# A change to a kernel

A Trainium2 kernel in raw Bass. Each change is traced through the code before it is run; then its result is given, and at the end why.

## The inputs

From the reference program:

~~~python
D_MODEL = 1024
BATCH = 1
SEQ = 512
DEPTH = 2
ATT_WIDTH = D_MODEL // 2
ATT_HEADS = 8
HEAD_DIM = ATT_WIDTH // ATT_HEADS
Q_BLOCK = 128
GMLP_WIDTH = D_MODEL // 4
GMLP_GROUPS = 4
GMLP_GROUP_DIM = GMLP_WIDTH // GMLP_GROUPS
CHUNK = 128
CONV_WIDTH = D_MODEL // 4
CONV_GROUPS = 4
CONV_K = 3
MIX_WIDTH = ATT_WIDTH + GMLP_WIDTH + CONV_WIDTH
SPLIT_SIZES = (ATT_WIDTH, ATT_WIDTH, ATT_WIDTH, ATT_HEADS,
               GMLP_WIDTH, GMLP_WIDTH,
               CONV_WIDTH, CONV_WIDTH, CONV_WIDTH)
IN_COLS = sum(SPLIT_SIZES)
PEER_HEADS = 8
N_KEYS = 128
N_EXPERTS = N_KEYS * N_KEYS
PEER_TOPK = 16
D_KEY = 256
D_HALF = D_KEY // 2
PEER_CHUNK = 128
EPS = 1e-6
kernel_name = "hybrid_fox_gmlp_conv_peer"
_drawn_inputs = setup_inputs
def setup_inputs(seed: int = 0) -> dict:
    key = jax.random.key(seed)
    ks = jax.random.split(key, 16)
    f32 = jnp.float32
    nrm = lambda k, shp: jax.random.normal(k, shp, dtype=f32)
    return {
        "x": nrm(ks[0], (BATCH, SEQ, D_MODEL)),
        "norm1_g": 1.0 + 0.05 * nrm(ks[1], (DEPTH, D_MODEL)),
        "w_in": nrm(ks[2], (DEPTH, D_MODEL, IN_COLS)) * D_MODEL ** -0.5,
        "b_forget": 3.0 + 0.5 * nrm(ks[3], (DEPTH, ATT_HEADS)),
        "sgu_norm_g": 1.0 + 0.05 * nrm(ks[4], (DEPTH, GMLP_WIDTH)),
        "w_spatial": nrm(ks[5], (DEPTH, GMLP_GROUPS, CHUNK, CHUNK)) * CHUNK ** -0.5,
        "b_spatial": 1.0 + 0.1 * nrm(ks[6], (DEPTH, GMLP_GROUPS, CHUNK)),
        "conv_w": nrm(ks[7], (DEPTH, CONV_K, CONV_WIDTH)) * CONV_K ** -0.5,
        "mix_norm_g": 1.0 + 0.05 * nrm(ks[8], (DEPTH, MIX_WIDTH)),
        "w_out": nrm(ks[9], (DEPTH, MIX_WIDTH, D_MODEL)) * MIX_WIDTH ** -0.5,
        "norm2_g": 1.0 + 0.05 * nrm(ks[10], (DEPTH, D_MODEL)),
        "w_query": nrm(ks[11], (DEPTH, D_MODEL, PEER_HEADS * D_KEY)) * D_MODEL ** -0.5,
        "sub_keys": nrm(ks[12], (DEPTH, 2, N_KEYS, D_HALF)) * D_HALF ** -0.5,
        "expert_u": nrm(ks[13], (DEPTH, N_EXPERTS, D_MODEL)) * D_MODEL ** -0.5,
        "expert_v": nrm(ks[14], (DEPTH, N_EXPERTS, D_MODEL)) * PEER_HEADS ** -0.5,
        "final_g": 1.0 + 0.05 * nrm(ks[15], (D_MODEL,)),
    }
def setup_inputs(seed=0):
    import zlib
    import numpy as np
    out = dict(_drawn_inputs(seed))
    spreads = {}
    factors = {}
    for name, (base, spread) in spreads.items():
        noise = np.random.default_rng([zlib.crc32(name.encode()), seed]).standard_normal(out[name].shape)
        drawn = base * np.exp(spread * noise) if base else spread * noise
        out[name] = __import__('jax').numpy.asarray(drawn.astype(out[name].dtype))
    for name, factor in factors.items():
        out[name] = (out[name] * factor).astype(out[name].dtype)
    return out
~~~

## The kernel

This version passes the check below. Parts that the changes do not touch are left out, as marked.

~~~python
from contextlib import ExitStack
import concourse.bass as bass
from concourse import mybir
ALU = mybir.AluOpType
ACT = mybir.ActivationFunctionType
AX = mybir.AxisListType
F32 = mybir.dt.float32
BF16 = mybir.dt.bfloat16
U32 = mybir.dt.uint32
P = 128
EPS = 1e-6
NEG = -3.0e38
MASKED = -1e30
SLAB = 512
NSLAB = 3
RING = 6
T_LAG, V_LAG, O_LAG, AT_LAG = 2, 3, 4, 5
DEEP = 3
NBUF = 8
GROUP = 2
BODY = 8
PARTS = 8
EARLY = 6
def trunk_kernel(nc, x_d, norm1_g, w_in, b_forget, sgu_g, w_spatial, b_spatial, conv_w, mix_g, w_out,
                 norm2_g, w_query, sub_keys, uv, final_g, out_d):
    L = norm1_g.shape[0]
    T, D = x_d.shape
    TILES = T // P
    DC = D // P
    H = b_forget.shape[1]
    AW = D // 2
    DH = AW // H
    GW = sgu_g.shape[1]
    GG = w_spatial.shape[2]
    GD = GW // GG
    CW = conv_w.shape[3] * P
    CC = CW // P
    AC = AW // P
    GC = GW // P
    KEYS = sub_keys.shape[3]
    NE = uv.shape[0] // L
    PH = w_query.shape[3] // 2 // P
    UNITS = 2 * PH
    K = 16
    SLOTS = PH * K
    HC = PH // 2
    CS = HC * K
    SCALE = float(DH) ** -0.5
    NQ = UNITS // (SLAB // P)
    LOOP = SLOTS // PARTS // BODY
    O_Q, O_K, O_V = 0, AW, 2 * AW
    O_F = 3 * AW
    O_G = O_F + H
    O_C = O_G + 2 * GW
    N_IN = 6
    N_OUT = D // SLAB
    SLABS = N_IN + N_OUT + NQ + 1
    S_F, S_C, S_G, S_V, S_Q, S_K, S_O = 0, 1, 2, 3, 4, 5, 6
    S_QY = S_O + N_OUT
    UN = TILES * H
    order = [("T1", i, f) for i in range(TILES) for f in range(2)]
# ... lines 62 to 68 left out
        order += [("P", s - T_LAG)] if T_LAG <= s < UN + T_LAG else []
        order += [("AT", (s - AT_LAG) // H)] if s >= AT_LAG and (s - AT_LAG) % H == H - 1 else []
    order += [(n, f, i) for f in range(N_OUT) for i in range(TILES) for n in ("OA", "OG", "OC")]
    order += [("T2", i, f) for i in range(TILES) for f in range(2)]
    for c in range(NQ):
        order += [("QA", c)] + ([("SA", c - 1)] if c else [])
    order += [("QB", 0), ("SA", NQ - 1)]
    for c in range(1, EARLY):
        order += [("QB", c), ("SB", c - 1)]
    order += [("SB", EARLY - 1)]
    def late(q):
        return range(EARLY + 2 * q, min(EARLY + 2 * q + 2, UNITS)) if q >= 0 else ()
    for q in range(PARTS):
        order += [("SB", c) for c in late(q - 2)] + [("QB", c) for c in late(q)]
    assert not late(PARTS - 3)
    place = {key: n for n, key in enumerate(order)}
    PER = len(order)
    def turn(l, *key):
        return l * PER + place[key]
    ctx = ExitStack()
    with ctx:
        def sb(name, shape, dt=F32):
            return ctx.enter_context(nc.sbuf_tensor(name, shape, dt))
        def sem(name):
            return ctx.enter_context(nc.semaphore(name))
        banks = [ctx.enter_context(nc.psum_tensor(f"bank{n}", [P, 512], F32)) for n in range(8)]
        x = sb("x", [P, TILES, D])
        h_nat = sb("h_nat", [P, TILES, D])
        wide = sb("wide", [P, TILES, DC, P])
        arena = sb("arena", [P, NBUF, 2 * D])
        slabs = [sb(f"slab{n}", [P, DC * SLAB]) for n in range(NSLAB)]
        scores = sb("scores", [P, TILES, UNITS, KEYS])
# ... lines 101 to 114 left out
        eidx = sb("eidx", [P, 2, SLOTS], U32)
# ... lines 116 to 122 left out
        flat = arena[:].rearrange("p a b -> p (a b)")
        def cut(region, at, shape):
            n = 1
            for s in shape:
                n *= s
            v = region[:, at:at + n]
            if len(shape) == 2:
                v = v.rearrange("p (a b) -> p a b", a=shape[0])
            return v, at + n
        at = 0
        qT, at = cut(flat, at, [AC, T])
        kT, at = cut(flat, at, [AC, T])
        v_nat, at = cut(flat, at, [TILES, AW])
        negF, at = cut(flat, at, [H, T])
        mixT, at = cut(flat, at, [DC, T])
        ug, at = cut(flat, at, [TILES, 2 * GW])
        TB = T - P
        qyA, _ = cut(gain[:], 0, [2, SLAB])
        sflat = scores[:].rearrange("p a b c -> p (a b c)")
        at = 0
        logit, at = cut(sflat, at, [DEEP, T])
        prob, at = cut(sflat, at, [DEEP, T])
        probT, at = cut(sflat, at, [2, T])
        o_att, at = cut(sflat, at, [2, AW])
        at = 0
        zpad, at = cut(sflat, at, [CC, T + 2])
        y_cv, at = cut(sflat, at, [CC, T])
        c_c, at = cut(sflat, at, [CC, T])
        vn, at = cut(sflat, at, [TILES, GW])
        zf, at = cut(sflat, at, [4, T])
        sgu_b, at = cut(sflat, at, [GW])
        wsp, at = cut(sflat, at, [GG, P])
        assert at <= TILES * UNITS * KEYS, at
        wflat = wide[:].rearrange("p a b c -> p (a b c)")
        qyB = [cut(region, n * TB, [TB])[0] for region in (gain[:], wflat) for n in range(2)]
        class Scratch:
            def __init__(self, region, at):
                self.cand, at = cut(region, at, [K * K])
                self.vals, at = cut(region, at, [2 * HC, K])
                kidx, at = cut(region, at, [2 * HC, K])
                self.top, at = cut(region, at, [HC, K])
                tidx, at = cut(region, at, [HC, K])
                tsel, at = cut(region, at, [CS])
                self.tself, at = cut(region, at, [CS])
                self.epart, at = cut(region, at, [2, CS])
                self.onehot, at = cut(region, max(at, UNITS // 2 * KEYS), [CS * K])
                assert at <= region.shape[1]
                self.kidx, self.tidx, self.tsel = kidx.bitcast(U32), tidx.bitcast(U32), tsel.bitcast(U32)
        first_scratch, later_scratch = Scratch(flat, 2 * AC * T), Scratch(sflat, 0)
        def scratch(t, c):
            return later_scratch if t or c else first_scratch
        def chunk_no(l, t, c):
            return 2 * (l * TILES + t) + c
        junk = wflat[:, 0:D]
        ss, ms, rstd = stat[:, 0:4], stat[:, 4:8], stat[:, 8:12]
        ssm = stat[:, 12:24]
        rm = stat[:, 24:36]
        rmax, nmax = stat[:, 84:87], stat[:, 87:90]
        rsum, rinv = stat[:, 90:93], stat[:, 93:96]
        gs, gr = stat[:, 44:60], stat[:, 60:76]
        dn = stat[:, 76:84]
        s_const = sem("const_loaded")
        s_layer = sem("layer_const_loaded")
        s_gain = sem("gain_loaded")
# ... lines 187 to 189 left out
        free = [sem(f"bank{n}_free") for n in range(RING)]
        s_vec = sem("vector_step")
        s_act = sem("scalar_step")
        s_sq = sem("square_summed")
        s_ms = sem("mean_square_ready")
        s_rms = sem("inverse_rms_ready")
        s_h = sem("h_ready")
# ... lines 197 to 207 left out
        s_oh = sem("head_out_ready")
        s_x = sem("x_mixed")
        s_sc = sem("exp_scores_ready")
        s_idx = sem("routing_ready")
        s_gexp = sem("gate_logits_ready")
        s_stage = sem("index_staged")
        s_land = [sem(f"slot_landed{n}") for n in range(NBUF)]
# ... lines 215 to 223 left out
        def wait_full(eng, l, *key):
            n = turn(l, *key)
            eng.wait_ge(full[n % RING], n // RING + 1)
            return banks[n % RING]
        def wait_free(eng, l, *key):
            n = turn(l, *key)
            if n >= RING:
                eng.wait_ge(free[n % RING], n // RING)
            return banks[n % RING]
        def is_full(ins, l, *key):
            ins.then_inc(full[turn(l, *key) % RING], 1)
        def is_free(ins, l, *key):
            ins.then_inc(free[turn(l, *key) % RING], 1)
        last_turn = [("CC", CC - 1), ("CB", CC - 1), ("G", TILES - 1), ("V", TILES - 1), ("Q", AC - 1), ("K", AC - 1)]
        last_turn += [("OC", f, TILES - 1) for f in range(N_OUT)]
        last_turn += [("QA", 0)] + [("QB", (f + 1) * (SLAB // P) - 1) for f in range(NQ)]
        rms_of_layer = [rstd, gr, rm, rstd]
        RMS = len(rms_of_layer)
        def acc_banks(t):
            return banks[6:8] if t % 2 == 0 else banks[4:6]
        def slab_no(l, s):
            return l * SLABS + s
        def slab_view(l, s, cols=SLAB):
            return slabs[slab_no(l, s) % NSLAB][:, 0:DC * cols].rearrange("p (c n) -> p c n", c=DC)
        def wait_slab(eng, l, s):
            n = slab_no(l, s)
            loads = sum(2 if m % SLABS == 0 else 1 for m in range(n % NSLAB, n + 1, NSLAB))
            eng.wait_ge(s_slab[n % NSLAB], 16 * loads)
        block = ctx.enter_context(nc.Block())
        @block.sync
        def _(sp):
            sp.dma_start(x[:], x_d.rearrange("(i p) d -> p i d", p=P)).then_inc(s_const, 16)
            for l in range(L):
                def parameters():
                    if l:
                        sp.wait_ge(s_xe, l * TILES)
                    sp.dma_start(gain[:], norm1_g[l:l + 1, :].broadcast_to([P, D])).then_inc(s_gain, 16)
                    sp.dma_start(sgu_b[:], sgu_g[l:l + 1, :].broadcast_to([P, GW])).then_inc(s_layer, 16)
                    sp.dma_start(wsp[:], w_spatial[l]).then_inc(s_layer, 16)
                    sp.dma_start(bsp[:], b_spatial[l]).then_inc(s_layer, 16)
                    sp.dma_start(mixg[:], mix_g[l]).then_inc(s_layer, 16)
                    sp.dma_start(cw[:], conv_w[l]).then_inc(s_layer, 16)
                    sp.dma_start(bf[:], b_forget[l].unsqueeze(1)).then_inc(s_layer, 16)
                    sp.dma_start(keysT[:], sub_keys[l]).then_inc(s_layer, 16)
# ... lines 268 to 302 left out
        def _(pool):
# ... lines 304 to 317 left out
            def inverse_roots(n, dst):
                pool.wait_ge(s_ms, n + 1)
                nc.gpsimd.tensor_tensor(dst, dst, neghalf[:, 0:dst.shape[1]], ALU.pow).then_inc(s_rms, 1)
            def gather_chunk(n0, t, c0):
                with pool.Fori(0, CS // BODY) as it:
                    for b in range(BODY):
                        j = b % NBUF
                        pool.wait_ge(s_used, it * BODY + (n0 + b + 1))
                        pool.nop(nofuse=True)
                        nc.gpsimd.tensor_copy(stage[:, j:j + 1],
                                              eidx[:, t % 2, bass.ds(it * BODY + (c0 + b), 1)])\
                          .then_inc(s_stage, 1)
                        pool.wait_ge(s_stage, it * BODY + (n0 + b + 1))
                        pool.nop(nofuse=True)
                        nc.gpsimd.indirect_dma_start(
                            arena[:, j, :], None, uv,
                            bass.IndirectOffsetOnAxis(ap=stage[:, j:j + 1], axis=0)).then_inc(s_land[j], 16)
            for l in range(L):
# ... lines 336 to 339 left out
                    inverse_roots(l * RMS + k, dst)
                for t in range(TILES):
                    n0 = (l * TILES + t) * SLOTS
                    for c in range(2):
                        pool.wait_ge(s_idx, chunk_no(l, t, c) + 1)
                        gather_chunk(n0 + c * CS, t, c * CS)
            inverse_roots(L * RMS, rstd)
        @block.scalar
        def _(act):
            steps = [0]
            def step(ins):
                steps[0] += 1
                ins.then_inc(s_act, 1)
                act.wait_ge(s_act, steps[0])
            def copy_out(dst, l, *key, scale=1.0):
                b = wait_full(act, l, *key)
                n = 1
                for s in dst.shape[1:]:
                    n *= s
                is_free(nc.scalar.activation(dst, b[0:dst.shape[0], 0:n].rearrange("p (a b) -> p a b", a=dst.shape[1])
                                             if len(dst.shape) == 3 else b[0:dst.shape[0], 0:n],
                                             ACT.Copy, scale=scale), l, *key)
            squared = [0]
            def square(src, total):
                if squared[0]:
                    act.wait_ge(s_sq, squared[0])
                squared[0] += 1
                nc.scalar.activation(junk[:, 0:src.shape[1]], src, ACT.Square, accum_out=total).then_inc(s_sq, 1)
            act.wait_ge(s_const, 16)
            for l in range(L):
# ... lines 370 to 393 left out
                for i in range(TILES):
                    act.wait_ge(s_og, l * TILES + i + 1)
                    square(ug[:, i, 0:GW], ssm[:, 4 + i:5 + i])
                for s in range(UN + O_LAG):
                    if s < UN:
                        d, W = s % DEEP, (s // H + 1) * P
                        act.wait_ge(s_nmax, l * UN + s + 1)
                        nc.scalar.activation(prob[:, d, 0:W], logit[:, d, 0:W], ACT.Exp, bias=nmax[:, d:d + 1],
                                             accum_out=rsum[:, d:d + 1]).then_inc(s_exp, 1)
# ... lines 403 to 405 left out
                    if s >= O_LAG and (s - O_LAG) % H == H - 1:
                        act.wait_ge(s_oh, l * UN + s - O_LAG + 1)
                        i = (s - O_LAG) // H
                        square(o_att[:, i % 2, :], ssm[:, i:i + 1])
                for i in range(TILES):
                    act.wait_ge(s_x, l * TILES + i + 1)
                    square(x[:, i, :], ss[:, i:i + 1])
                for i in range(TILES):
                    copy_out(wide[:, i, 0:DC // 2, :], l, "T2", i, 0)
                def gate_exp(t, c):
                    act.wait_ge(s_gexp, chunk_no(l, t, c) + 1)
                    top = scratch(t, c).top
                    nc.scalar.activation(top, top, ACT.Exp).then_inc(s_sc, 1)
                for c in range(NQ):
                    copy_out(qyA[:, c % 2, :], l, "QA", c)
                    if c >= 3:
                        copy_out(scores[:, 0, 4 * c - 4:4 * c, :], l, "SA", c - 1)
                copy_out(qyB[0], l, "QB", 0)
                copy_out(scores[:, 0, UNITS - 4:UNITS, :], l, "SA", NQ - 1)
                for c in range(1, EARLY):
                    copy_out(qyB[c % 4], l, "QB", c)
                    copy_out(scores[:, 1:TILES, c - 1, :], l, "SB", c - 1)
                copy_out(scores[:, 1:TILES, EARLY - 1, :], l, "SB", EARLY - 1)
                gate_exp(0, 0)
                for t in range(TILES):
                    for q in range(PARTS):
                        if t == 0:
                            for c in late(q - 1):
                                copy_out(qyB[c % 4], l, "QB", c)
                        if q == PARTS // 2 - 1:
                            gate_exp(t, 1)
                        if q == PARTS - 1 and t + 1 < TILES:
                            gate_exp(t + 1, 0)
                        if q % (PARTS // 2) == 0:
                            act.wait_ge(s_idx, chunk_no(l, t, q // (PARTS // 2)) + 1)
                        c0 = q * LOOP * BODY
                        n0 = (l * TILES + t) * SLOTS + c0
                        with act.Fori(0, LOOP) as it:
                            nc.scalar.activation(gstage[:], gate[:, t % 2, bass.ds(it * BODY + c0, BODY)], ACT.Copy)
                            for b in range(0, BODY, GROUP):
                                group = slice(b, b + GROUP)
                                done = n0 + b + GROUP
                                act.wait_ge(s_dot, it * BODY + done)
                                nc.scalar.activation(gelu[:, group], dots[:, group], ACT.Gelu_apprx_tanh)\
                                  .then_inc(s_ge, GROUP)
                                act.wait_ge(s_ge, it * BODY + done)
                                for k in range(b, b + GROUP):
                                    nc.scalar.activation(wts[:, k:k + 1], gelu[:, k:k + 1], ACT.Copy,
                                                         scale=gstage[:, k:k + 1]).then_inc(s_w, 1)
                                act.wait_ge(s_w, it * BODY + done)
                                for k in range(b, b + GROUP):
                                    act.wait_ge(s_used, it * BODY + (n0 + k + 1))
                                    nc.scalar.activation(diag[:, k % NBUF, :], ident[:], ACT.Copy,
                                                         scale=wts[:, k:k + 1]).then_inc(s_dg, 1)
            for i in range(TILES):
                act.wait_ge(s_xe, (L - 1) * TILES + i + 1)
                square(x[:, i, :], ss[:, i:i + 1])
        @block.vector
        def _(dve):
            V = nc.vector
            steps = [0]
            squares = [0]
            def step(ins):
                steps[0] += 1
                ins.then_inc(s_vec, 1)
                dve.wait_ge(s_vec, steps[0])
            def copy_out(dst, l, *key):
                b = wait_full(dve, l, *key)
                n = 1
                for s in dst.shape[1:]:
                    n *= s
                src = b[:, 0:n].rearrange("p (a b) -> p a b", a=dst.shape[1]) if len(dst.shape) == 3 else b[:, 0:n]
                is_free(V.tensor_copy(dst, src), l, *key)
            roots = [0]
            def mean_square(dst, src, width):
                return V.tensor_scalar(dst, src, 1.0 / width, EPS, ALU.mult, ALU.add)
            def wait_roots(ins):
                ins.then_inc(s_ms, 1)
                roots[0] += 1
                dve.wait_ge(s_rms, roots[0])
            def norm_scales():
                squares[0] += TILES
                dve.wait_ge(s_sq, squares[0])
                wait_roots(mean_square(rstd, ss, D))
            def norm(i):
                return V.scalar_tensor_tensor(out=h_nat[:, i, :], in0=x[:, i, :], scalar=rstd[:, i:i + 1],
                                              in1=gain[:], op0=ALU.mult, op1=ALU.mult)
            def topk_head(l, t, h):
                w, k = scratch(t, h // HC), h % HC
                if t < 2:
                    for key in (("SA", 2 * h // 4),) if t == 0 else (("SB", 2 * h), ("SB", 2 * h + 1)):
                        n = turn(l, *key)
                        dve.wait_ge(free[n % RING], n // RING + 1)
                for half in range(2):
                    s, v, n = scores[:, t, 2 * h + half, :], w.vals[:, 2 * k + half, :], w.kidx[:, 2 * k + half, :]
                    step(V.max(v[:, 0:8], s))
                    V.max_index(n[:, 0:8], v[:, 0:8], s)
                    step(V.match_replace(s, v[:, 0:8], s, NEG))
                    step(V.max(v[:, 8:16], s))
                    step(V.max_index(n[:, 8:16], v[:, 8:16], s))
                s, v, n = w.cand, w.top[:, k, :], w.tidx[:, k, :]
                step(V.tensor_tensor(s.rearrange("p (a b) -> p a b", a=K),
                                     w.vals[:, 2 * k, :].unsqueeze(2).broadcast_to([P, K, K]),
                                     w.vals[:, 2 * k + 1, :].unsqueeze(1).broadcast_to([P, K, K]), ALU.add))
                step(V.max(v[:, 0:8], s))
                V.max_index(n[:, 0:8], v[:, 0:8], s)
                step(V.match_replace(s, v[:, 0:8], s, NEG))
                step(V.max(v[:, 8:16], s))
                step(V.max_index(n[:, 8:16], v[:, 8:16], s))
            def expert_numbers(l, t, c):
                w = scratch(t, c)
                step(V.tensor_copy(dn[:, 0:HC], w.top[:, :, 0]))
                V.tensor_tensor(w.top, w.top, dn[:, 0:HC].unsqueeze(2).broadcast_to([P, HC, K]),
                                ALU.subtract).then_inc(s_gexp, 1)
                places = w.tidx.rearrange("p h k -> p (h k)")
                oh = w.onehot.rearrange("p (a b) -> p a b", b=K)
                oh4 = w.onehot.rearrange("p (h a b) -> p h a b", h=HC, b=K)
                for half in range(2):
                    if half == 0:
                        step(V.tensor_scalar(w.tsel, places, 4, None, ALU.logical_shift_right))
                    else:
                        step(V.tensor_scalar(w.tsel, places, 15, None, ALU.bitwise_and))
                    V.tensor_copy(w.tself, w.tsel)
                    ep = w.epart[:, half, :]
                    ep3 = ep.rearrange("p (h k) -> p h k", h=HC)
                    step(V.tensor_copy(ep3, w.kidx.rearrange("p (h f) k -> p h f k", f=2)[:, :, half, :]))
                    step(V.tensor_tensor(oh, iota[:].unsqueeze(1).broadcast_to([P, CS, K]),
                                         w.tself.unsqueeze(2).broadcast_to([P, CS, K]), ALU.is_equal))
                    step(V.tensor_tensor(oh4, oh4, ep3.unsqueeze(2).broadcast_to([P, HC, K, K]), ALU.mult))
                    step(V.tensor_reduce(ep, oh, AX.X, ALU.add))
                step(V.scalar_tensor_tensor(out=w.epart[:, 0, :], in0=w.epart[:, 0, :], scalar=float(KEYS),
                                            in1=w.epart[:, 1, :], op0=ALU.mult, op1=ALU.add))
                step(V.tensor_scalar(w.epart[:, 0, :], w.epart[:, 0, :], float(l * NE), None, ALU.add))
                step(V.tensor_copy(eidx[:, t % 2, c * CS:(c + 1) * CS], w.epart[:, 0, :]))
            def gates(l, t, c):
                w = scratch(t, c)
                dve.wait_ge(s_sc, chunk_no(l, t, c) + 1)
                step(V.tensor_reduce(dn[:, 0:HC], w.top, AX.X, ALU.add))
                step(V.reciprocal(dn[:, 0:HC], dn[:, 0:HC]))
                V.tensor_tensor(gate[:, t % 2, c * CS:(c + 1) * CS].rearrange("p (h k) -> p h k", h=HC), w.top,
                                dn[:, 0:HC].unsqueeze(2).broadcast_to([P, HC, K]), ALU.mult).then_inc(s_idx, 1)
            def routing_part(l, t, q):
                t, c = (t, 1) if q < PARTS // 2 else (t + 1, 0)
                if t < TILES:
                    for k in ((0,), (1,), (2, 3), ())[q % 4]:
                        topk_head(l, t, c * HC + k)
                    if q % 4 == 3:
                        expert_numbers(l, t, c)
                        gates(l, t, c)
            def add_experts(l, t):
                dve.wait_ge(s_acc, l * TILES + t + 1)
                for f in range(2):
                    xs = x[:, t, f * 512:(f + 1) * 512]
                    ins = V.tensor_tensor(xs, acc_banks(t)[f][:], xs, ALU.add)
                ins.then_inc(s_xe, 1)
            dve.wait_ge(s_const, 16)
            for l in range(L):
                dve.wait_ge(s_gain, 16 * (2 * l + 1))
                dve.wait_ge(s_layer, 16 * 7 * (l + 1))
                norm_scales()
                for i in range(TILES):
                    norm(i).then_inc(s_h, 1)
                    if i:
                        copy_out(wide[:, i - 1, DC // 2:DC, :], l, "T1", i - 1, 1)
# ... lines 570 to 635 left out
                is_free(V.tensor_copy(ssm[:, 8:8 + TILES], b[:, 0:TILES]), l, "CS")
# ... lines 637 to 645 left out
                for s in range(UN + AT_LAG):
                    if s < UN:
# ... lines 648 to 654 left out
                        n = turn(l, "S", s)
                        dve.wait_ge(free[n % RING], n // RING + 1)
                        V.tensor_scalar(nmax[:, d:d + 1], rmax[:, d:d + 1], -1.0, None, ALU.mult).then_inc(s_nmax, 1)
                    if O_LAG <= s < UN + O_LAG:
                        w = s - O_LAG
                        i, h = w // H, w % H
                        dve.wait_ge(s_pv, l * UN + w + 1)
                        if w >= 2 * H and h == 0:
                            dve.wait_ge(s_sq, squares[0] + TILES + (i - 2) + 1)
                        V.tensor_scalar(o_att[:, i % 2, h * DH:(h + 1) * DH], banks[6 + w % 2][:, 0:DH],
                                        rinv[:, w % DEEP:w % DEEP + 1], None, ALU.mult).then_inc(s_oh, 1)
                    if T_LAG <= s < UN + T_LAG:
                        w = s - T_LAG
# ... lines 668 to 673 left out
                                                b[:].rearrange("p (c n) -> p c n", c=AC),
                                                mixg[:, 0:AC].unsqueeze(2).broadcast_to([P, AC, P]), ALU.mult),
                                l, "AT", i)
                squares[0] += 2 * TILES
                dve.wait_ge(s_sq, squares[0])
                n = turn(l, "CS")
                dve.wait_ge(free[n % RING], n // RING + 1)
                step(mean_square(rm[:, 0:4], ssm[:, 0:4], AW))
                step(mean_square(rm[:, 4:8], ssm[:, 4:8], GW))
                wait_roots(mean_square(rm[:, 8:12], ssm[:, 8:12], CW))
                for f in range(N_OUT):
                    for i in range(TILES):
                        xs = x[:, i, f * SLAB:(f + 1) * SLAB]
                        for k, key in enumerate(("OA", "OG", "OC")):
# ... lines 688 to 691 left out
                            n = turn(l, key, f, i)
                            dve.wait_ge(free[n % RING], n // RING + 1)
                        if f == N_OUT - 1:
                            dve.nop().then_inc(s_x, 1)
                dve.wait_ge(s_gain, 16 * (2 * l + 2))
                norm_scales()
                for i in range(TILES):
                    norm(i).then_inc(s_h, 1)
                    if i:
                        copy_out(wide[:, i - 1, DC // 2:DC, :], l, "T2", i - 1, 1)
                copy_out(wide[:, TILES - 1, DC // 2:DC, :], l, "T2", TILES - 1, 1)
                for c in range(2):
                    copy_out(scores[:, 0, 4 * c:4 * c + 4, :], l, "SA", c)
                    for k in ((0,), (1, 2, 3))[c]:
                        topk_head(l, 0, k)
                expert_numbers(l, 0, 0)
                gates(l, 0, 0)
                for t in range(TILES):
                    for q in range(PARTS):
                        n0 = (l * TILES + t) * SLOTS + q * LOOP * BODY
                        if t == 0:
                            for c in late(q - 3):
                                copy_out(scores[:, 1:TILES, c, :], l, "SB", c)
                        routing_part(l, t, q)
                        with dve.Fori(0, LOOP) as it:
# ... lines 717 to 726 left out
                dve.wait_ge(s_xe, (l + 1) * TILES)
            dve.wait_ge(s_gain, 16 * (2 * L + 1))
            norm_scales()
            for i in range(TILES):
                norm(i).then_inc(s_out, 1)
        @block.tensor
        def _(pe):
            def mm(out, lhsT, rhs, start, stop):
                return nc.tensor.matmul(out, lhsT, rhs, start=start, stop=stop)
            def transposes(l, i, name, f):
                b = wait_free(pe, l, name, i, f)
                for c in range(DC // 2):
                    col = (f * (DC // 2) + c) * P
                    ins = nc.tensor.transpose(b[:, c * P:(c + 1) * P], h_nat[:, i, col:col + P], ident[:])
                is_full(ins, l, name, i, f)
            def feature_major(l, s, cols, c0, m, *key):
                b = wait_free(pe, l, *key)
                w = slab_view(l, s, cols)
                for c in range(DC):
                    ins = mm(b[0:m, :], w[:, c, c0:c0 + m], wide[:, :, c, :], c == 0, c == DC - 1)
                is_full(ins, l, *key)
            def token_major(l, s, i, *key):
                b = wait_free(pe, l, *key)
                w = slab_view(l, s)
                for c in range(DC):
                    ins = mm(b[:], wide[:, i, c, :], w[:, c, :], c == 0, c == DC - 1)
                is_full(ins, l, *key)
            def zeros(bank, opens):
                for c in range(4):
                    ins = mm(bank[:, c * P:(c + 1) * P], ident16[:], zero16[:], opens and c == 0,
                             not opens and c == 3)
                return ins
            def in_sbuf(l, *key):
                n = turn(l, *key)
                pe.wait_ge(free[n % RING], n // RING + 1)
            pe.wait_ge(s_setup, 9)
            pe.nop().then_inc(s_used, NBUF)
            for l in range(L):
# ... lines 765 to 818 left out
                for s in range(UN + AT_LAG):
                    if s < UN:
                        i, h = s // H, s % H
                        W = (i + 1) * P
# ... lines 823 to 861 left out
                            for c in range(lo, hi):
                                ins = mm(b[:], mixT[:, c, i * P:(i + 1) * P], w[:, c, :], c == lo, c == hi - 1)
                            is_full(ins, l, key, f, i)
                for i in range(TILES):
                    pe.wait_ge(s_h, (2 * l + 1) * TILES + i + 1)
                    for f in range(2):
                        transposes(l, i, "T2", f)
                for i in range(TILES):
                    for f in range(2):
                        in_sbuf(l, "T2", i, f)
                per = SLAB // P
                def first_queries(c):
                    wait_slab(pe, l, S_QY + c)
                    b = wait_free(pe, l, "QA", c)
                    w = slab_view(l, S_QY + c)
                    for u in range(per):
                        for k in range(DC):
                            ins = mm(b[:, u * P:(u + 1) * P], w[:, k, u * P:(u + 1) * P], wide[:, 0, k, :],
                                     k == 0, k == DC - 1)
                    is_full(ins, l, "QA", c)
                def first_scores(c):
                    in_sbuf(l, "QA", c)
                    b = wait_free(pe, l, "SA", c)
                    for u in range(per):
                        ins = mm(b[:, u * KEYS:(u + 1) * KEYS], qyA[:, c % 2, u * P:(u + 1) * P], keysT[:, u % 2, :],
                                 True, True)
                    is_full(ins, l, "SA", c)
                def unit_queries(c):
                    s = S_QY + 1 + c // per
                    if c % per == 0:
                        wait_slab(pe, l, s)
                    b = wait_free(pe, l, "QB", c)
                    w = slab_view(l, s)
                    for k in range(DC):
                        ins = mm(b[:, 0:TB], w[:, k, (c % per) * P:(c % per + 1) * P], wide[:, 1:TILES, k, :],
                                 k == 0, k == DC - 1)
                    is_full(ins, l, "QB", c)
                def unit_scores(c):
                    in_sbuf(l, "QB", c)
                    b = wait_free(pe, l, "SB", c)
                    for i in range(TILES - 1):
                        ins = mm(b[:, i * KEYS:(i + 1) * KEYS], qyB[c % 4][:, i * P:(i + 1) * P], keysT[:, c % 2, :],
                                 True, True)
                    is_full(ins, l, "SB", c)
                for c in range(NQ):
                    first_queries(c)
                    if c:
                        first_scores(c - 1)
                unit_queries(0)
                first_scores(NQ - 1)
                for c in range(1, EARLY):
# ... lines 913 to 915 left out
                for t in range(TILES):
# ... lines 917 to 923 left out
                        zeros(acc[f], True)
                    for q in range(PARTS):
                        if t == 0:
                            for c in late(q - 2):
                                unit_scores(c)
                            for c in late(q):
                                unit_queries(c)
                        n0 = (l * TILES + t) * SLOTS + q * LOOP * BODY
                        with pe.Fori(0, LOOP) as it:
                            for b in range(BODY):
                                j = b % NBUF
# ... lines 935 to 943 left out
def kernel(x, norm1_g, w_in, b_forget, sgu_norm_g, w_spatial, b_spatial, conv_w, mix_norm_g, w_out,
# ... lines 945 to 948 left out
    def chunked(w):
        l, d, n = w.shape
        return w.reshape(l, d // P, P, n).transpose(0, 2, 1, 3)
    L, D = norm1_g.shape
# ... lines 953 to 971 left out
    for name, a in arrays.items():
        a = np.ascontiguousarray(a)
        fed[f"in_{name}"] = a
        args.append(nc.dram_tensor(f"in_{name}", a.shape, mybir.dt.from_np(a.dtype), kind="ExternalInput").ap())
    out = nc.dram_tensor("out_0", arrays["x"].shape, F32, kind="ExternalOutput").ap()
# ... lines 977 to 980 left out
~~~

## The check

Each version is built for the chip and then run in the instruction-level simulator with its race detector on. The run must end, and the outputs must be finite and agree with the reference within bounds. A version can fail by a data race, a semaphore race, a deadlock, NaN or inf, wrong values, a read of memory that it has not written, or a refusal by the build. The simulator fills memory that was never written with NaN and refuses most reads of bytes that still belong to an earlier tile. The race detector takes semaphore waits and drains, with what follows from them, as order. Queue order serves between TensorE's matmuls and transposes, except in the row-tile case below; on another engine it does not order a compute instruction's write after an earlier compute instruction's read, whatever the distance. It also counts as data races, when nothing orders them, two engines on one PSUM bank and 32-partition quadrant, reads included; two matmuls from different row tiles of one tiling mode into one bank and quadrant; and two Pool instructions in which different Q7 cores both read or both write the same 16 partitions, the cores being counted from each operand's start partition. A wait on an engine's compute instruction covers its earlier compute instructions. Most reads of SBUF or PSUM bytes last written under another tensor's name are refused, padding included.

## Change 1, to the kernel above

~~~diff
--- before.py
+++ after.py
@@ -20,7 +20,7 @@
 GROUP = 2
 BODY = 8
 PARTS = 8
-EARLY = 6
+EARLY = 4
 def trunk_kernel(nc, x_d, norm1_g, w_in, b_forget, sgu_g, w_spatial, b_spatial, conv_w, mix_g, w_out,
                  norm2_g, w_query, sub_keys, uv, final_g, out_d):
     L = norm1_g.shape[0]
@@ -43,7 +43,9 @@
     UNITS = 2 * PH
     K = 16
     SLOTS = PH * K
-    HC = PH // 2
+    HC = 2
+    CHUNKS = PH // HC
+    PC = PARTS // CHUNKS
     CS = HC * K
     SCALE = float(DH) ** -0.5
     NQ = UNITS // (SLAB // P)
@@ -69,18 +71,20 @@
         order += [("P", s - T_LAG)] if T_LAG <= s < UN + T_LAG else []
         order += [("AT", (s - AT_LAG) // H)] if s >= AT_LAG and (s - AT_LAG) % H == H - 1 else []
     order += [(n, f, i) for f in range(N_OUT) for i in range(TILES) for n in ("OA", "OG", "OC")]
-    order += [("T2", i, f) for i in range(TILES) for f in range(2)]
-    for c in range(NQ):
-        order += [("QA", c)] + ([("SA", c - 1)] if c else [])
+    order += [("T2", i, f) for i in range(2) for f in range(2)] + [("QA", 0)]
+    order += [("T2", i, f) for i in range(2, TILES) for f in range(2)] + [("SA", 0), ("QA", 1)]
+    for c in range(2, NQ):
+        order += [("QA", c), ("SA", c - 1)]
     order += [("QB", 0), ("SA", NQ - 1)]
     for c in range(1, EARLY):
         order += [("QB", c), ("SB", c - 1)]
     order += [("SB", EARLY - 1)]
     def late(q):
-        return range(EARLY + 2 * q, min(EARLY + 2 * q + 2, UNITS)) if q >= 0 else ()
+        first = EARLY + 2 * (q - 1)
+        return range(first, min(first + 2, UNITS)) if q >= 1 else ()
     for q in range(PARTS):
-        order += [("SB", c) for c in late(q - 2)] + [("QB", c) for c in late(q)]
-    assert not late(PARTS - 3)
+        order += [("QB", c) for c in late(q)] + [("SB", c) for c in late(q - 1)]
+    assert not late(PARTS - 1)
     place = {key: n for n, key in enumerate(order)}
     PER = len(order)
     def turn(l, *key):
@@ -156,23 +160,30 @@
         wflat = wide[:].rearrange("p a b c -> p (a b c)")
         qyB = [cut(region, n * TB, [TB])[0] for region in (gain[:], wflat) for n in range(2)]
         class Scratch:
-            def __init__(self, region, at):
-                self.cand, at = cut(region, at, [K * K])
+            def __init__(self, small, cand, onehot):
+                region, at = small
                 self.vals, at = cut(region, at, [2 * HC, K])
                 kidx, at = cut(region, at, [2 * HC, K])
                 self.top, at = cut(region, at, [HC, K])
                 tidx, at = cut(region, at, [HC, K])
                 tsel, at = cut(region, at, [CS])
                 self.tself, at = cut(region, at, [CS])
-                self.epart, at = cut(region, at, [2, CS])
-                self.onehot, at = cut(region, max(at, UNITS // 2 * KEYS), [CS * K])
-                assert at <= region.shape[1]
+                self.epart, self.end = cut(region, at, [2, CS])
+                self.cand, _ = cut(*cand, [K * K])
+                self.onehot, _ = cut(*onehot, [CS * K])
                 self.kidx, self.tidx, self.tsel = kidx.bitcast(U32), tidx.bitcast(U32), tsel.bitcast(U32)
-        first_scratch, later_scratch = Scratch(flat, 2 * AC * T), Scratch(sflat, 0)
+        free_at = 2 * AC * T
+        first_scratch = Scratch((sflat, (2 * UNITS - 4) * KEYS), (flat, free_at), (flat, free_at + K * K))
+        later_scratch = Scratch((sflat, 0), (wflat, 2 * TB), (sflat, 2 * HC * KEYS))
+        assert first_scratch.end <= 2 * UNITS * KEYS and later_scratch.end <= 2 * HC * KEYS
+        assert CS * K <= 2 * HC * KEYS and 2 * TB + K * K <= D
         def scratch(t, c):
             return later_scratch if t or c else first_scratch
+        def next_chunk(t, q):
+            c = q // PC + 1
+            return (t, c) if c < CHUNKS else (t + 1, 0)
         def chunk_no(l, t, c):
-            return 2 * (l * TILES + t) + c
+            return CHUNKS * (l * TILES + t) + c
         junk = wflat[:, 0:D]
         ss, ms, rstd = stat[:, 0:4], stat[:, 4:8], stat[:, 8:12]
         ssm = stat[:, 12:24]
@@ -208,7 +219,8 @@
         s_oh = sem("head_out_ready")
         s_x = sem("x_mixed")
         s_sc = sem("exp_scores_ready")
-        s_idx = sem("routing_ready")
+        s_idx = sem("expert_numbers_ready")
+        s_gates = sem("gates_ready")
         s_gexp = sem("gate_logits_ready")
         s_stage = sem("index_staged")
         s_land = [sem(f"slot_landed{n}") for n in range(NBUF)]
@@ -237,7 +249,7 @@
         last_turn = [("CC", CC - 1), ("CB", CC - 1), ("G", TILES - 1), ("V", TILES - 1), ("Q", AC - 1), ("K", AC - 1)]
         last_turn += [("OC", f, TILES - 1) for f in range(N_OUT)]
         last_turn += [("QA", 0)] + [("QB", (f + 1) * (SLAB // P) - 1) for f in range(NQ)]
-        rms_of_layer = [rstd, gr, rm, rstd]
+        rms_of_layer = [rstd, gr, rm] + [rstd[:, i:i + 1] for i in range(TILES)]
         RMS = len(rms_of_layer)
         def acc_banks(t):
             return banks[6:8] if t % 2 == 0 else banks[4:6]
@@ -340,7 +352,7 @@
                     inverse_roots(l * RMS + k, dst)
                 for t in range(TILES):
                     n0 = (l * TILES + t) * SLOTS
-                    for c in range(2):
+                    for c in range(CHUNKS):
                         pool.wait_ge(s_idx, chunk_no(l, t, c) + 1)
                         gather_chunk(n0 + c * CS, t, c * CS)
             inverse_roots(L * RMS, rstd)
@@ -410,34 +422,38 @@
                 for i in range(TILES):
                     act.wait_ge(s_x, l * TILES + i + 1)
                     square(x[:, i, :], ss[:, i:i + 1])
-                for i in range(TILES):
-                    copy_out(wide[:, i, 0:DC // 2, :], l, "T2", i, 0)
                 def gate_exp(t, c):
                     act.wait_ge(s_gexp, chunk_no(l, t, c) + 1)
                     top = scratch(t, c).top
                     nc.scalar.activation(top, top, ACT.Exp).then_inc(s_sc, 1)
-                for c in range(NQ):
+                act.wait_ge(s_sq, squared[0])
+                for i in range(2):
+                    copy_out(wide[:, i, 0:DC // 2, :], l, "T2", i, 0)
+                act.wait_ge(s_h, (2 * l + 2) * TILES)
+                copy_out(qyA[:, 0, :], l, "QA", 0)
+                for i in range(2, TILES):
+                    copy_out(wide[:, i, 0:DC // 2, :], l, "T2", i, 0)
+                for c in range(1, NQ):
                     copy_out(qyA[:, c % 2, :], l, "QA", c)
-                    if c >= 3:
+                    if c >= 2:
                         copy_out(scores[:, 0, 4 * c - 4:4 * c, :], l, "SA", c - 1)
+                    if c == 2:
+                        gate_exp(0, 0)
                 copy_out(qyB[0], l, "QB", 0)
                 copy_out(scores[:, 0, UNITS - 4:UNITS, :], l, "SA", NQ - 1)
                 for c in range(1, EARLY):
                     copy_out(qyB[c % 4], l, "QB", c)
                     copy_out(scores[:, 1:TILES, c - 1, :], l, "SB", c - 1)
                 copy_out(scores[:, 1:TILES, EARLY - 1, :], l, "SB", EARLY - 1)
-                gate_exp(0, 0)
                 for t in range(TILES):
                     for q in range(PARTS):
                         if t == 0:
                             for c in late(q - 1):
                                 copy_out(qyB[c % 4], l, "QB", c)
-                        if q == PARTS // 2 - 1:
-                            gate_exp(t, 1)
-                        if q == PARTS - 1 and t + 1 < TILES:
-                            gate_exp(t + 1, 0)
-                        if q % (PARTS // 2) == 0:
-                            act.wait_ge(s_idx, chunk_no(l, t, q // (PARTS // 2)) + 1)
+                        if q % PC == PC - 1 and chunk_no(0, t, q // PC) + 1 < CHUNKS * TILES:
+                            gate_exp(*next_chunk(t, q))
+                        if q % PC == 0:
+                            act.wait_ge(s_gates, chunk_no(l, t, q // PC) + 1)
                         c0 = q * LOOP * BODY
                         n0 = (l * TILES + t) * SLOTS + c0
                         with act.Fori(0, LOOP) as it:
@@ -536,20 +552,21 @@
                 step(V.scalar_tensor_tensor(out=w.epart[:, 0, :], in0=w.epart[:, 0, :], scalar=float(KEYS),
                                             in1=w.epart[:, 1, :], op0=ALU.mult, op1=ALU.add))
                 step(V.tensor_scalar(w.epart[:, 0, :], w.epart[:, 0, :], float(l * NE), None, ALU.add))
-                step(V.tensor_copy(eidx[:, t % 2, c * CS:(c + 1) * CS], w.epart[:, 0, :]))
+                V.tensor_copy(eidx[:, t % 2, c * CS:(c + 1) * CS], w.epart[:, 0, :]).then_inc(s_idx, 1)
+                dve.wait_ge(s_idx, chunk_no(l, t, c) + 1)
             def gates(l, t, c):
                 w = scratch(t, c)
                 dve.wait_ge(s_sc, chunk_no(l, t, c) + 1)
                 step(V.tensor_reduce(dn[:, 0:HC], w.top, AX.X, ALU.add))
                 step(V.reciprocal(dn[:, 0:HC], dn[:, 0:HC]))
                 V.tensor_tensor(gate[:, t % 2, c * CS:(c + 1) * CS].rearrange("p (h k) -> p h k", h=HC), w.top,
-                                dn[:, 0:HC].unsqueeze(2).broadcast_to([P, HC, K]), ALU.mult).then_inc(s_idx, 1)
+                                dn[:, 0:HC].unsqueeze(2).broadcast_to([P, HC, K]), ALU.mult).then_inc(s_gates, 1)
             def routing_part(l, t, q):
-                t, c = (t, 1) if q < PARTS // 2 else (t + 1, 0)
+                t, c = next_chunk(t, q)
                 if t < TILES:
-                    for k in ((0,), (1,), (2, 3), ())[q % 4]:
+                    for k in range(q % PC * HC // PC, (q % PC + 1) * HC // PC):
                         topk_head(l, t, c * HC + k)
-                    if q % 4 == 3:
+                    if q % PC == PC - 1:
                         expert_numbers(l, t, c)
                         gates(l, t, c)
             def add_experts(l, t):
@@ -674,6 +691,15 @@
                                                 b[:].rearrange("p (c n) -> p c n", c=AC),
                                                 mixg[:, 0:AC].unsqueeze(2).broadcast_to([P, AC, P]), ALU.mult),
                                 l, "AT", i)
+                def mean_square_2(i):
+                    dve.wait_ge(s_sq, squares[0] + i + 1)
+                    mean_square(rstd[:, i:i + 1], ss[:, i:i + 1], D).then_inc(s_ms, 1)
+                def norm_2(i):
+                    if i == 0:
+                        dve.wait_ge(s_gain, 16 * (2 * l + 2))
+                    roots[0] += 1
+                    dve.wait_ge(s_rms, roots[0])
+                    norm(i).then_inc(s_h, 1)
                 squares[0] += 2 * TILES
                 dve.wait_ge(s_sq, squares[0])
                 n = turn(l, "CS")
@@ -693,24 +719,29 @@
                             dve.wait_ge(free[n % RING], n // RING + 1)
                         if f == N_OUT - 1:
                             dve.nop().then_inc(s_x, 1)
-                dve.wait_ge(s_gain, 16 * (2 * l + 2))
-                norm_scales()
-                for i in range(TILES):
-                    norm(i).then_inc(s_h, 1)
-                    if i:
-                        copy_out(wide[:, i - 1, DC // 2:DC, :], l, "T2", i - 1, 1)
-                copy_out(wide[:, TILES - 1, DC // 2:DC, :], l, "T2", TILES - 1, 1)
-                for c in range(2):
-                    copy_out(scores[:, 0, 4 * c:4 * c + 4, :], l, "SA", c)
-                    for k in ((0,), (1, 2, 3))[c]:
-                        topk_head(l, 0, k)
+                            if i >= 2:
+                                norm_2(i - 2)
+                            if i >= 1:
+                                mean_square_2(i - 1)
+                norm_2(TILES - 2)
+                mean_square_2(TILES - 1)
+                copy_out(wide[:, 0, DC // 2:DC, :], l, "T2", 0, 1)
+                norm_2(TILES - 1)
+                for i in range(1, TILES):
+                    copy_out(wide[:, i, DC // 2:DC, :], l, "T2", i, 1)
+                copy_out(scores[:, 0, 0:4, :], l, "SA", 0)
+                for k in range(HC):
+                    topk_head(l, 0, k)
                 expert_numbers(l, 0, 0)
                 gates(l, 0, 0)
+                n = turn(l, "SA", NQ - 1)
+                dve.wait_ge(free[n % RING], n // RING + 1)
+                squares[0] += TILES
                 for t in range(TILES):
                     for q in range(PARTS):
                         n0 = (l * TILES + t) * SLOTS + q * LOOP * BODY
-                        if t == 0:
-                            for c in late(q - 3):
+                        if t * PARTS + q <= PARTS:
+                            for c in late(t * PARTS + q - 2):
                                 copy_out(scores[:, 1:TILES, c, :], l, "SB", c)
                         routing_part(l, t, q)
                         with dve.Fori(0, LOOP) as it:
@@ -862,13 +893,10 @@
                             for c in range(lo, hi):
                                 ins = mm(b[:], mixT[:, c, i * P:(i + 1) * P], w[:, c, :], c == lo, c == hi - 1)
                             is_full(ins, l, key, f, i)
-                for i in range(TILES):
+                def activations(i):
                     pe.wait_ge(s_h, (2 * l + 1) * TILES + i + 1)
                     for f in range(2):
                         transposes(l, i, "T2", f)
-                for i in range(TILES):
-                    for f in range(2):
-                        in_sbuf(l, "T2", i, f)
                 per = SLAB // P
                 def first_queries(c):
                     wait_slab(pe, l, S_QY + c)
@@ -903,10 +931,21 @@
                         ins = mm(b[:, i * KEYS:(i + 1) * KEYS], qyB[c % 4][:, i * P:(i + 1) * P], keysT[:, c % 2, :],
                                  True, True)
                     is_full(ins, l, "SB", c)
-                for c in range(NQ):
+                for i in range(2):
+                    activations(i)
+                for f in range(2):
+                    in_sbuf(l, "T2", 0, f)
+                first_queries(0)
+                for i in range(2, TILES):
+                    activations(i)
+                first_scores(0)
+                first_queries(1)
+                for c in range(2, NQ):
                     first_queries(c)
-                    if c:
-                        first_scores(c - 1)
+                    first_scores(c - 1)
+                for i in range(1, TILES):
+                    for f in range(2):
+                        in_sbuf(l, "T2", i, f)
                 unit_queries(0)
                 first_scores(NQ - 1)
                 for c in range(1, EARLY):
@@ -924,10 +963,10 @@
                         zeros(acc[f], True)
                     for q in range(PARTS):
                         if t == 0:
-                            for c in late(q - 2):
-                                unit_scores(c)
                             for c in late(q):
                                 unit_queries(c)
+                            for c in late(q - 1):
+                                unit_scores(c)
                         n0 = (l * TILES + t) * SLOTS + q * LOOP * BODY
                         with pe.Fori(0, LOOP) as it:
                             for b in range(BODY):
~~~

### Trace

1. Hunks in diff order.
- Constants: EARLY 4, HC 2, CHUNKS 4, PC 2, CS 32.
- Turn order: T2, QA and SA interleaved; `late` shifted; QB before SB in each part.
- `Scratch` split over scores, arena and wide; `next_chunk`, `chunk_no`.
- New `s_gates`; `s_idx` moves to `expert_numbers`.
- `rms_of_layer` grows to 7, with four `rstd` columns.
- Pool: 4 chunks per tile.
- ACT: T2/QA/SA copies and `gate_exp` reordered.
- DVE: per-tile norm 2 inside the OC loop, SA and SB copies moved.
- PE: `activations`, `first_queries`, `first_scores` and the late units reordered.

2. `late`: q=1 gives 4,5; q=2 gives 6,7; q=6 gives 14,15; q=7 gives range(16,16), so the assert holds. In tile 0, PE does QB late(q) then SB late(q-1), ending with SB 14,15 at q=7. ACT copies QB late(q-1) at q. DVE copies SB late(8t+q-2), ending with late(6) at t=1, q=0. Each unit is copied once.

3. Turns counted from T2(0,0)=0: T2 takes 0..3, QA0 4, T2 5..8, SA0 9, QA1 10, QA2 11, SA1 12, QA3 13, SA2 14, QB0 15, SA3 16, QB1 17, SB0 18, QB2 19, SB1 20, QB3 21, SB2 22, SB3 23. PE issues exactly this order. Does the six-bank ring deadlock? Turn 7 needs turn 1, which DVE frees before `norm_2(TILES - 1)`. Turn 8 needs turn 2, freed by ACT before its `s_h` wait. Turn 9 needs turn 3, which DVE frees after norm 3. Turn 10 needs QA0, which ACT frees once all `s_h` have come; PE has transposed tile 3 by then. Turn 15 needs SA0, from DVE. No cycle.

4. Late ring: q=1 uses 24,25; q=2 uses 26..29; q=3 uses 30..33; q=4 uses 34..37; q=7 uses 46,47. Turn 34 needs 28 (SB4), which DVE copies at q=3. Turn 32 needs 26 (QB6), which ACT copies at q=3, before its own Fori. Turn 46 needs 40 (SB10), which DVE copies at q=6. PE at part q therefore needs DVE at q-1 and ACT at the head of q; both depend only on PE's earlier parts.

5. `act.wait_ge(s_h, (2 * l + 2) * TILES)` guards the QA0 copy into `gain`. All four norm reads carry `s_h`, eight per layer, so overwriting gain is ordered. QA2 overwrites `qyA[:, 0]`, read by SA0, whose copy belongs to DVE. ACT waits for QA2 full, and PE issued SA0 before it; the check lets a wait on a compute instruction cover the engine's earlier compute instructions. QA3 over QA1 closes the same way through SA1. `qyB[0]` follows ACT's SA2 copy; `qyB[1]` follows SA3.

6. `junk` is wflat[0:1024], and wide tile 0 occupies it. ACT waits `s_sq` before the first T2 copy. DVE's copy into wide[:,0,4:8] follows `mean_square_2(TILES - 1)`, which waits for the fourth square. Neither can meet a junk write.

7. Norm counts: `s_ms` rises 7 per layer (norm 1, groups, mix, four tiles), matching RMS=7. DVE takes ms(0); norm(0), ms(1); norm(1), ms(2); norm(2), ms(3); norm(3). Each norm waits the next `roots` value. The squares wait is `squares[0] + i + 1` after adding 8; TILES is added later, before the next layer. `neghalf[:, 0:1]` matches a column. The consecutive Pool ops start on the same partition, so each core meets its own rows. ACT squares tile i only needs `s_x`, incremented before DVE waits for it. The norm-2 gain load is left out (SP lines 268 to 302), so its own waits cannot be read.

8. First scratch: small at 28*128=3584, with 64+64+32+32+32+32+64=320 words, ending at 3904. That is scores tile 1, units 12 to 14. Can an SB copy destroy it? ACT writes units 0..3. DVE writes unit 12 at q=7, after `gates(l, 0, 0)`. No. Cand 4096..4352 and onehot 4352..4864 lie in arena slot 2. Can a gather hit them now that `s_idx` comes before `gates`? The increment is on the eidx copy, after the stepped reduce of onehot, and `gates` uses only `top` and `dn`, outside the arena, besides writing `gate`, outside it too. The gather is safe. Every PE read of mixT precedes T2 and hence this point.

9. Later scratch: small 0..320 in tile 0 units 0..3, used by chunk 0 already. Onehot 512..1024 covers units 4..7, written for chunk 1 only after heads 2 and 3 are ranked. Cand is wflat 768..1024; qyB ends at 768. QA3 reads wide[:,0] there, but DVE waits for SA3's free before the part loop. QB reads only tiles 1:4. In the next layer ACT's junk write follows `gate_exp(3, 3)`, hence the last cand read. SB units for tile 1 are waited per head by `topk_head`; head 7 of tile 1 comes at t=1, q=5, after SB 14,15 at q=0.

10. Chunks: `next_chunk(0, 0)` is (0,1), `(0, 7)` gives (1,0), `(3, 7)` gives (4,0), which DVE skips and ACT skips by 15+1<16 being false. At odd q both sides exchange `s_gexp` and `s_sc` before Fori q. ACT waits `s_gates` at even q for the chunk finished in the preceding part. Pool runs 4 trips of 8 per chunk, 128 per tile. The early `gate_exp(0, 0)` needs SA0, heads 0 and 1 only, all DVE work; `dn` is rewritten after `s_sc`, so its earlier read is done. Gate and eidx halves are reused two tiles later, behind `s_sc` and the landed gathers.

11. The SB 14,15 drain now lies in t=1, while `acc_banks(1)` is banks 4:6, part of the ring. Are `zeros` there ordered after DVE's copies? Formerly the copies came before DVE's q=7 dots, so the diag chain ordered them. Now an explicit free wait is needed if either last turn falls in bank 4 or 5. The order entries 62 to 68 and PE lines 917 to 923 are left out, so neither the banks nor the wait can be read. If the wait exists, it does not deadlock: DVE reaches that copy needing only tile 0's work.

12. Weighing: every printed access closes. The riskiest printed one is the gather over arena slot 2, closed by the increment moved onto the eidx copy after the onehot reduce. The open point is the accumulator banks at t=1, which would be a race if either last turn falls in bank 4 or 5 unguarded. The change deliberately extends the drain to `t * PARTS + q <= PARTS`, but that proves nothing about lines 917 to 923. The printed lines show no fault, so the forecast is a pass, with a PSUM race as the alternative.

Verdict before the run: it passes the check (chance of passing: 70 in 100).

### Result

The version passed the check.

## Why change 1 passed

A near version failed with a data race:

~~~text
RaceCondition: Single-core race (core 0)
WRITE(arena) without proper synchronization with prior op READ(arena) which is DVE instruction #330, but this WRITE is only synchronized with DVE instructions through #327. The current op is SDMA packets on SWDGE queue 0 (qPoolDynamic) engines 0,1,2,3,4,5,6,7,8,9,10,11,12,13,14,15 (#2 on engine 0).
Prior Instruction I-10456 : DVE TensorTensor wait:S[vector_step]>=95 out=[dt.float32@gate_set:[[256, 128], [1, 32]]] in=[dt.float32@arena_set+4224:[[16384, 128], [1, 32]], dt.float32@stat_set+76:[[96, 128], [1, 2], [0, 16]]] op=AluOpType.mult  update:S[gates_ready]++1
[cut]
~~~

From that version to this one:

~~~diff
--- before.py
+++ after.py
@@ -174,7 +174,7 @@
                 self.kidx, self.tidx, self.tsel = kidx.bitcast(U32), tidx.bitcast(U32), tsel.bitcast(U32)
         free_at = 2 * AC * T
-        first_scratch = Scratch((flat, free_at), (flat, free_at + 512), (flat, free_at + 1024))
+        first_scratch = Scratch((sflat, (2 * UNITS - 4) * KEYS), (flat, free_at), (flat, free_at + K * K))
         later_scratch = Scratch((sflat, 0), (wflat, 2 * TB), (sflat, 2 * HC * KEYS))
-        assert first_scratch.end <= free_at + 512 and later_scratch.end <= 2 * HC * KEYS
+        assert first_scratch.end <= 2 * UNITS * KEYS and later_scratch.end <= 2 * HC * KEYS
         assert CS * K <= 2 * HC * KEYS and 2 * TB + K * K <= D
         def scratch(t, c):
~~~

The riskiest point is that this change moves the `s_idx` increment forward, onto the `eidx` copy, while `gates` still runs afterwards and reads `w.top`. Of `s_idx` and `s_gates`, Pool waits only for `s_idx` before it gathers into `arena[:, j, :]`. Nothing of the first chunk's scratch that `gates` touches may therefore lie in the arena.

`first_scratch = Scratch((sflat, (2 * UNITS - 4) * KEYS), ...)` keeps that so. The small buffers sit in scores at 3584 to 3904, with `top` at 3712. Only `cand` (4096 to 4352) and `onehot` (4352 to 4864) remain in arena slot 2. Their last accesses precede the `eidx` copy, behind stepped instructions. The scores bytes are rewritten by the SB copies of units 12 and 13 at part 7 and of unit 14 at t=1, q=0, after `gates(l, 0, 0)` on the same engine and its `s_gates`/`s_sc` exchanges.

The near version had `(flat, free_at)`: `top` at 4096 + 128 = 4224, exactly the offset in the message. DVE #330 is the multiply of `gates`. The gather is ordered only through #327, which counts back over the reciprocal and the reduce to the `eidx` copy. The deciding rule, that a wait on a compute instruction covers it and its engine's earlier compute instructions but not later ones, comes from the check's text and the message. On a chip the same missing order would stand; not run.

The trace in hindsight. The forecast was right. Step 8 decided it: the gather is safe because "`gates` uses only `top` and `dn`, outside the arena", precisely the near version's fault.

Step 8's "Every PE read of mixT precedes T2" is true but argues about another buffer: `cand` and `onehot` overlie `v_nat` (4096 to 6144), while `mixT` starts at 10240. It also left unchecked that 3584 to 3904 overlies `probT`.

Step 11 rested on left-out order and PE lines. The pass settles for the simulator that the later SB 14 and 15 drain does not race with `zeros`, though not by which line. Step 7's unseen gain load is settled likewise.

To carry over. When a semaphore that releases a buffer to a DMA gather is moved to an earlier instruction, list every operand of the instructions after it and compute its offset against the gathered region.
